# Two-layer block: bidirectional state-space scan with gated mixing, then gated attention

A Trainium2 kernel in Tile, and a series of changes to it. Each change is traced through the code, then its result is given.

The kernel handles 384 tokens as three tiles of 128 with width 2048; layer 0 runs a two-directional state-space scan and a gated mix, and layer 1 runs attention with four key heads and one cached block. Weights arrive as 1024-wide units by DMA, and `split` makes a high and a low `F32R` part on the Scalar and Vector engines, so each step of a wide product is three matmuls, mostly into one of five `mm` banks. Foreground code in `wstat` and `xstat` issues matmuls and calls `tick()`, which advances Python generators that trace the rest of the work between them. `live`, `kept_bank`, `sm_free`, `heads` and `flags` decide when a generator may go on while the program is traced. Tile orders the data dependences and the reuse of slots, and `in_order` links each instruction to the one before it on its engine.

## The inputs

The reference program's inputs, by name, type and shape:

~~~text
x_prompt: float32 [1, 128, 2048]
x_sample: float32 [1, 256, 2048]
state_l0_ssm_fwd: float32 [1, 32, 64, 128]
state_l0_ssm_bwd: float32 [1, 32, 64, 128]
cache_l1_k: float32 [1, 128, 4, 128]
cache_l1_v: float32 [1, 128, 4, 128]
c: float32 [1, 2048]
c_ctx: float32 [2048]
mod_w0: float32 [2048, 6144]
mod_b0: float32 [6144]
norm_pre0: float32 [2048]
norm_post0: float32 [2048]
l0_w_in: float32 [2048, 12352]
l0_v_gain: float32 [2048]
l0_w_s: float32 [16, 128, 128]
l0_b_s: float32 [16, 128]
l0_conv_w: float32 [5, 4096]
l0_conv_b: float32 [4096]
l0_dt_bias: float32 [2, 32]
l0_a_log: float32 [2, 32]
l0_d_skip: float32 [2, 32]
l0_ssm_norm: float32 [2048]
l0_w_out: float32 [4096, 2048]
mod_w1: float32 [2048, 6144]
mod_b1: float32 [6144]
norm_pre1: float32 [2048]
norm_post1: float32 [2048]
l1_w_in: float32 [2048, 5120]
l1_q_norm: float32 [128]
l1_k_norm: float32 [128]
l1_w_out: float32 [2048, 2048]
~~~

## The kernel

This version passes the check below. Parts that the changes do not touch are left out, as marked.

~~~python
from contextlib import ExitStack
import numpy as np
import concourse.bass as bass
import concourse.tile as tile
from concourse import mybir
F32 = mybir.dt.float32
F32R = mybir.dt.float32r
AF = mybir.ActivationFunctionType
ALU = mybir.AluOpType
AX = mybir.AxisListType
PS = bass.MemoryType.PSUM
D = 2048
P = 128
NT = 3
T = NT * P
KC = D // P
EPS = 1e-6
PADW = 2 + P + 2 + 2 * P + 2
UNIT = 1024
RIM = 48
MM = 5
NR = 3
NS = 4
LAT = 0.12
LAT_PE = 0.2
BIG = 2.0 ** 100
TINY = 1.2e-38
SLACK = -2.3
ET = mybir.EngineType
RING = 6
SIDE = {1: (0, 2), 2: (0, 3), 3: (0, 3), 4: (2, 3), 5: (2, 3), 6: (2, 3), 7: (2, 3)}
KEEP = (ET.PE, ET.Activation, ET.DVE, ET.Pool, ET.SP)
class Clock:
    def __init__(self):
        self.at = dict.fromkeys(("PE", "V", "S", "G", "SP", "DMA"), 1.5)
        self.ready, self.used = {}, {}
        self.slots, self.since = {}, {}
    @staticmethod
    def keys(ap):
        lo = ap.offset
        hi = lo + sum((n - 1) * st for st, n in list(ap.ap)[1:])
        return [(ap.name, b) for b in range(lo // 128, hi // 128 + 1)]
    def tile(self, pool, tag, bufs, t):
        now = [x for x in self.slots.get((pool, tag), [])]
        if len(now) == bufs:
            old = min(now, key=lambda x: self.free(x))
            now.remove(old)
            self.since[t.name] = self.free(old)
        self.slots[pool, tag] = now + [t.name]
        return t
    def free(self, name):
        return max([0.0] + [self.used.get((name, b), 0.0) for b in range(64)]
                   + [self.ready.get((name, b), (0.0,))[0] for b in range(64)])
# ... lines 54 to 60 left out
    def last(self, ap, e=None):
        return max([self.when(ap, e=e)] + [self.used.get(k, 0.0) for k in self.keys(ap)])
    @staticmethod
    def size(ap):
        n = 1
        for _, m in list(ap.ap)[1:]:
            n *= m
        return n
# ... lines 69 to 109 left out
class Slots:
    def __init__(self, pool, name, bufs, clock):
        self.pool, self.name, self.bufs, self.clock = pool, name, bufs, clock
    def tile(self, shape, dtype, name, bufs=None):
        t = self.pool.tile(shape, dtype, name=name, **({} if bufs is None else {"bufs": bufs}))
        return self.clock.tile(self.name, name, bufs or self.bufs, t)
class Timed:
    def __init__(self, engine, name, clock):
        self.engine, self.name, self.clock = engine, name, clock
    def __getattr__(self, op):
        f = getattr(self.engine, op)
        def call(*a, **kw):
            i = f(*a, **kw)
            self.clock.note(self.name, op, a, kw)
            return i
        return call
class Pairs:
    def __init__(self, pool):
        self.pool, self.tiles = pool, {}
    def add(self, j):
        if j // 2 not in self.tiles:
            self.tiles[j // 2] = self.pool.tile([P, 2, T], F32R, name=f"r{j // 2}")
    def __getitem__(self, at):
        return self.tiles[at[1] // 2][(at[0], at[1] % 2) + tuple(at[2:])]
def build(tc, A, O):
    nc = tc.nc
    clock = Clock()
    V, S, G, PE, SP = (Timed(e, n, clock) for e, n in (
        (nc.vector, "V"), (nc.scalar, "S"), (nc.gpsimd, "G"), (nc.tensor, "PE"), (nc.sync, "SP")))
    BF16 = mybir.dt.bfloat16
    with ExitStack() as ctx:
        def pool(name, bufs=1, space=None, st=ctx, **kw):
            if space is not None:
                kw["space"] = space
            return Slots(st.enter_context(tc.tile_pool(name=name, bufs=bufs, **kw)), name, bufs, clock)
        const = pool("const")
        edge = pool("edge", 1, side="right")
        edge.tile([P, 120], F32, name="edge")
# ... lines 148 to 158 left out
        def spawn(g):
            gens.append([g, 0.0])
# ... lines 161 to 174 left out
        def until(cond):
            n = 0
            while not cond():
                if not tick():
                    clock.at["PE"] += 0.2
                n += 1
                assert n < 2000
        def drain():
            until(lambda: not gens)
        def has(*f):
            return all(x in flags for x in f)
        def bank():
            until(lambda: live[0] + kept_bank[0] < MM)
            return any_bank()
        def any_bank():
            live[0] += 1
            return mm.tile([P, 512], F32, name="mm")
        def free():
            live[0] -= 1
        def smt():
            until(lambda: sm_free)
            sm_free.remove(min(sm_free))
            return sm.tile([P, 512], F32, name="sm")
        def take():
            while not sm_free or min(sm_free) > clock.at["PE"] + SLACK:
                yield
            return smt()
        def give(ps):
            sm_free.append(clock.last(ps))
        plan = []
        def planned(kind, arr, idx):
            for i in idx:
                plan.append((kind, arr, i))
        state = {"dma": 0, "pre": 0, "next": 0, "ring": 0, "raws": 0, "ahead": RING}
        held = {}
        late = []
        def split(r, h, l):
            S.activation(h, r, AF.Copy)
            V.tensor_sub(l, r, h.bitcast(F32))
        def loads(i):
            while state["dma"] < len(plan):
# ... lines 216 to 222 left out
                else:
# ... lines 224 to 226 left out
                    r = raws.tile([P, UNIT], F32, name="raw")
# ... lines 228 to 234 left out
        def slots(kind):
            if kind != "w":
                ks = kept[kind]
                n = len(ks) - (2 if kind == "k" else 0)
                if 0 <= n < 6:
                    if n % 3 == 0:
                        name = ("hH", "hL", "aH", "aL")[n // 3 + (2 if kind == "k" else 0)]
                        kept[kind, "buf"] = (ah["pool"] if name == "aH" else acts).tile(
# ... lines 243 to 246 left out
            h = spl.tile([P, UNIT], F32R, name="wh")
            l = spl.tile([P, UNIT], F32R, name="wl")
# ... lines 249 to 271 left out
        def unit(want="w"):
# ... lines 273 to 279 left out
            return held.pop(i)
        def wstat(ps, xh, xl, k0=0):
            for uu in range(k0 // 8, 2):
                _, h, l = unit()
                hv = h.rearrange("p (k c) -> p k c", k=8)
                lv = l.rearrange("p (k c) -> p k c", k=8)
                for kk in range(8):
                    k = uu * 8 + kk
                    PE.matmul(ps, hv[:, kk], xh[:, k], start=k == k0, stop=False)
                    PE.matmul(ps, hv[:, kk], xl[:, k], start=False, stop=False)
                    PE.matmul(ps, lv[:, kk], xh[:, k], start=False, stop=k == KC - 1)
                    tick()
        def xstat(pss, xh, xl, tiles=(0, 1, 2), k0=0, k1=KC, again=None):
            for k in range(k0, k1):
                if k % 2 == 0 or k == k0:
                    if again:
                        h, l = kept[again][k // 2]
                        advance(state["next"] - 1)
                    else:
                        h, l = unit()[1:]
                    hv = h.rearrange("p (k c) -> p k c", k=2)
                    lv = l.rearrange("p (k c) -> p k c", k=2)
                kk = k % 2
                for t in tiles:
                    ts = slice(t * P, (t + 1) * P)
                    PE.matmul(pss[t], xh[:, k, ts], hv[:, kk], start=k == 0, stop=False)
                    PE.matmul(pss[t], xh[:, k, ts], lv[:, kk], start=False, stop=False)
                    PE.matmul(pss[t], xl[:, k, ts], hv[:, kk], start=False, stop=k == KC - 1)
                    tick()
# ... lines 309 to 311 left out
        def mixed(arr, idx, extra, every):
            for n, i in enumerate(idx):
                plan.append(("w", arr, i))
                for _ in range(int((n + 1) * every) - int(n * every)):
                    if extra:
                        plan.append(("m",) + extra.pop(0))
# ... lines 318 to 320 left out
        def job(what, kind, arr, idx):
            jobs[len(plan)] = what
            planned(kind, arr, [idx])
        def job_half(n=[0]):
            g, i = half[n[0]]
            n[0] += 1
            job(("half", g, i), "w", "win0", base[g] + 2 * i)
# ... lines 328 to 342 left out
        def plan_group(g, b):
            for i in range(4):
                planned("w", "win0", range(b + 2 * i + ((g, i) in half), b + 2 * i + 2))
# ... lines 346 to 368 left out
        cT = const.tile([P, KC, 2], F32, name="cT")
        SP.dma_start(out=cT, in_=A["cond"])
        scol = const.tile([P, KC, 2], F32, name="scol")
        sel = const.tile([P, 2], F32, name="sel")
        vec = const.tile([P, 12, KC], F32, name="vec")
        cm = const.tile([P, 4, P], F32, name="cm")
# ... lines 375 to 379 left out
        nhalf = const.tile([P, 4], F32, name="nhalf")
        G.memset(nhalf, -0.5)
        modA = [const.tile([P, KC, 2], F32, name=f"modA{l}") for l in range(2)]
        modB = [const.tile([P, KC, 2], F32, name=f"modB{l}") for l in range(2)]
        gcol = const.tile([P, 2, KC], F32, name="gcol")
        acc = const.tile([P, 2, 512], F32, name="acc")
        const.tile([P, RIM], F32, name="rim")
# ... lines 387 to 389 left out
        hH = acts.tile([P, KC, T], F32R, name="hH")
        hL = acts.tile([P, KC, T], F32R, name="hL")
        stx = ExitStack()
        px = pool("px", 1, st=stx, side="right")
        x0 = px.tile([P, NT, D], F32, name="x0")
        early = acts.tile([P, 6, UNIT], F32, name="aL")
# ... lines 396 to 401 left out
        def bc(ap, shape):
            return ap.to_broadcast(shape)
        def rstd(src, n, k=1, eps=EPS):
            t = small.tile([P, 4], F32, name="rs_t")
            r = small.tile([P, 4], F32, name="rs_r")
            V.tensor_scalar(t[:, :k], src, 1.0 / n, eps, op0=ALU.mult, op1=ALU.add)
            G.tensor_tensor(r[:, :k], t[:, :k], nhalf[:, :k], op=ALU.pow)
            return r
        def total(s):
            sr = small.tile([P, 1], F32, name="sr")
            V.tensor_reduce(sr, s, AX.X, ALU.add)
            return rstd(sr, D)
        def cols(n):
            return slice(n * 512, (n + 1) * 512)
        S.activation(scol, cT, AF.Tanh, scale=0.5)
        V.scalar_tensor_tensor(scol, scol, 1.0, cT, op0=ALU.add, op1=ALU.mult)
        V.tensor_scalar_mul(scol, scol, 0.5)
        def fold_mod(layer, j, n, sh, scl):
            b = modb[layer]
            V.tensor_tensor(modB[layer][:, j:j + n], sh, bc(b[:, 0, j:j + n].unsqueeze(2), [P, n, 2]), op=ALU.add)
# ... lines 422 to 425 left out
        def mod_done(layer, blk):
# ... lines 427 to 434 left out
            mr = small.tile([P, 256], F32, name="mr", bufs=1)
# ... lines 436 to 451 left out
            if blk == 11:
# ... lines 453 to 455 left out
                g = small.tile([32, P], F32, name="mr", bufs=1)
# ... lines 457 to 479 left out
        convw = pd.tile([P, 32, 6], F32, name="convw")
        st = ExitStack()
        p0 = pool("p0", 1, st=st)
        xT = p0.tile([P, KC, T], F32, name="xT")
        sc = p0.tile([P, KC, 32], F32, name="sc")
        V.memset(sc, 0.0)
        V.tensor_copy(sc[:, :, 0:2], scol)
        def x_in(t):
            x = x0[:, t]
            if t == 1:
                bs = p0.tile([P, 4, 6], F32, name="bs")
                for q in range(4):
                    V.bn_stats(bs[:, q], x[:, cols(q)])
                ba = small.tile([P, 2], F32, name="ba")
# ... lines 494 to 496 left out
            else:
                ss = small.tile([P, 4], F32, name="ss")
                jk = p0.tile([P, 512], BF16, name="junk")
# ... lines 500 to 514 left out
        def mod_cols(b, rb):
# ... lines 516 to 521 left out
            hb = p0.tile([P, 2, T], F32, name="hb", bufs=1)
# ... lines 523 to 528 left out
            split(hb, hH[:, js], hL[:, js])
        def one(o, wh, wl, k, stop):
            PE.matmul(o, wh, hH[:, k], start=k == 0, stop=False)
            PE.matmul(o, wh, hL[:, k], start=False, stop=False)
            PE.matmul(o, wl, hH[:, k], start=False, stop=stop)
        rows = []
        late_pool = []
        def row(j):
            if not rows:
# ... lines 538 to 541 left out
                rows.extend(late_pool[0].tile([P, 2, T], F32, name=f"r{j}") for j in range(KC // 2))
# ... lines 543 to 548 left out
        def pump():
            while state["dma"] < len(plan):
# ... lines 551 to 559 left out
                else:
# ... lines 561 to 563 left out
                    r = raws.tile([P, UNIT], F32, name="raw")
                SP.dma_start(out=r, in_=A[arr][idx])
                held[n] = [r, None, None]
                state["dma"] += 1
        def product(o, wh, wl, k, stop):
            return k, (wh, wl), lambda: one(o, wh, wl, k, stop)
        def close_w():
            open_w[0] -= 1
        def weights(n):
# ... lines 573 to 578 left out
            h = spl.tile([P, UNIT], F32R, name="wh")
            l = spl.tile([P, UNIT], F32R, name="wl")
# ... lines 581 to 597 left out
                def begin():
                    o.append(smt())
                def later(k):
                    return k, (hv[:, k], lv[:, k]), lambda: one(o[0][:, :T], hv[:, k], lv[:, k], k, k == 7)
                def end():
                    part[what[1:]] = row((12, 8, 6)[what[1] - 1] + what[2])
                    S.activation(part[what[1:]], o[0][:, :T], AF.Copy)
                    give(o[0])
                    close_w()
# ... lines 607 to 621 left out
        def mod_pair(two):
# ... lines 623 to 633 left out
            if u == 6:
                rb[b] = p0.tile([P, 512], F32, name="rb", bufs=1)
# ... lines 636 to 641 left out
        dth = p0.tile([P, KC, 64], F32R, name="dth")
        dtl = p0.tile([P, KC, 64], F32R, name="dtl")
        first, dt_ps = None, None
        while mod_at or w_at or rb or any(queue.values()):
# ... lines 646 to 667 left out
            if what == "x":
                x_transpose(*xts.pop(0))
                if not xts:
                    stx.close()
                    wide = pool("wide", 1, st=stx, side="right").tile([P, 6, UNIT], F32, name="wide")
# ... lines 673 to 691 left out
            else:
# ... lines 693 to 696 left out
                if what == "part" and k == KC - 1 and not queue["part"]:
                    for i in range(4):
# ... lines 699 to 703 left out
                        free()
        assert len(part) == len(half) + 4 and not held.keys() & set(range(phase))
        state["next"] = phase
        st.close()
# ... lines 708 to 711 left out
        aL = acts.tile([P, KC, T], F32R, name="aL")
        yb = pv0.tile([P, NT, 512], F32, name="v0")
        st = ExitStack()
        pw = pool("pw", 1, st=st)
        cumT = pd.tile([64, T], F32, name="cumT")
        bj = pd.tile([P, NT, 64], F32, name="bj")
        wdt = pd.tile([P, NT, 64], F32, name="wdt")
        ec = pd.tile([P, NT, 64], F32, name="ec")
        tot = pd.tile([P, NT, 64], F32, name="tot")
        dsk2 = pd.tile([P, 2, 32], F32, name="dsk2")
        dsk = pd.tile([P, 32], F32, name="dsk")
        arow = pd.tile([P, 64], F32, name="arow")
        dtb = pd.tile([64, 1], F32, name="dtb")
        S.dma_start(out=dsk2, in_=A["dskip"].partition_broadcast(P))
        S.dma_start(out=arow, in_=A["alog"].partition_broadcast(P))
        S.dma_start(out=dtb, in_=A["dtbias"])
        xpad = [pw.tile([P, PADW], F32, name=f"xpad{i}") for i in range(2)]
        for xp in xpad:
            G.memset(xp, 0.0)
        CW = PADW - 4
        def dt_gen():
            V.tensor_tensor(dsk, dsk2[:, 0], dsk2[:, 1], op=ALU.add)
            S.activation(arow, arow, AF.Exp)
            w = pw.tile([64, 4, T], F32, name="EE", bufs=2)
            z, e, u, lg = (w[:, i] for i in range(4))
            w = pw.tile([P, 4, NT, 64], F32, name="EE", bufs=2)
            dtt, da, cum, dm = (w[:, i] for i in range(4))
            eq = pw.tile([64, T], F32, name="tmp", bufs=1)
# ... lines 740 to 760 left out
            for t in range(NT):
                PE.transpose(ps[:, t * 64:(t + 1) * 64], z[:, t * P:(t + 1) * P], ident[0:64, 0:64])
            S.activation(dtt, ps[:, :NT * 64].rearrange("p (a b) -> p a b", a=NT), AF.Copy)
            give(ps)
            V.scalar_tensor_tensor(da, dtt, -1.0, bc(arow.unsqueeze(1), [P, NT, 64]), op0=ALU.mult, op1=ALU.mult)
# ... lines 766 to 779 left out
            for t in range(NT):
                PE.transpose(ps[0:64, t * P:(t + 1) * P], cum[:, t], ident)
            S.activation(cumT, ps[0:64, :T], AF.Copy)
            give(ps)
            SP.dma_start(out=cum_d, in_=cumT)
            flags.add("cum")
            S.activation(wdt, wdt, AF.Exp)
# ... lines 787 to 796 left out
        def conv_gen(g, i, ps):
            ch = (2 * g, 2 * g + 1, 16 + g, 24 + g)[i]
            xp = xpad[i % 2]
            while cvl[0] >= 2:
                yield
            cvl[0] += 1
            while xpl[i % 2] is not None:
                yield
            xpl[i % 2] = i
            for o, cs in ((2, slice(0, P)), (4 + P, slice(P, T))):
# ... lines 807 to 811 left out
                else:
                    S.activation(dst, ps[:, cs], AF.Copy)
            if g > 0:
                free()
            c = pw.tile([P, CW], F32, name="cv", bufs=2)
# ... lines 817 to 822 left out
            yield c
            in_row = g % 2 == 1 and (g < 7 or i < 2)
            before = (6, i) if g == 7 and i > 1 else (5, i + 2) if g == 7 else (g - 2, i)
            while before[0] >= 0 and ("cs", *before) not in flags:
                yield
            if in_row:
                o = row((14 if g == 7 else 12) + i)
            elif i < 2:
                if g not in cs01:
                    cs01[g] = pw.tile([P, 2, T], F32, name="cs01", bufs=1)
                o = cs01[g][:, i]
            else:
                o = pw.tile([P, T], F32, name=f"cs{i}", bufs=1)
# ... lines 836 to 844 left out
        def zs_gen(q, pss):
            yield
            while q > 0 and ("zfree", 2 * q - 1) not in flags:
                yield
            zp = pw.tile([P, NT, 512], F32, name="zs", bufs=1)
# ... lines 850 to 857 left out
        def decay_gen():
            while "cum" not in flags:
                yield
            src = cum_d.rearrange("(d h) t -> h d t", d=2)
            cbs = {}
            def load(n):
                if n < 32:
                    cbs[n] = pw.tile([P, 2, NT, P], F32, name="cb", bufs=4)
                    SP.dma_start(out=cbs[n].rearrange("p d a b -> p d (a b)"), in_=src[n].partition_broadcast(P))
            def mask(n):
                if n < 32:
                    for d in range(2):
                        G.affine_select(cbs[n][:, d], cbs[n][:, d], [[0, NT], [(1, -1)[d], P]], ALU.is_ge, -BIG,
                                        0, (-1, 1)[d])
            def add(n):
                E = Et[n // 4][:, :, n % 4]
                V.tensor_tensor(E, E, cbs.pop(n)[:, 1], op=ALU.add)
                if n % 4 == 3:
                    flags.add(("Eok", n // 4))
            load(0)
            load(1)
            while "dt" not in flags:
                yield
            yield cbs[0]
            mask(0)
            yield (cbs[0], cbs[1])
            for n in range(32):
                g, h = n // 4, n % 4
                if h == 0:
                    while g > 1 and ("E", g - 2, 2) not in flags:
                        yield
                    Et[g] = pw.tile([P, NT, 4, P], F32, name="EE", bufs=2)
# ... lines 890 to 899 left out
            add(31)
        busy = set()
        def ssd_gen():
            for g in range(8):
                hs, hb = slice(4 * g, 4 * g + 4), slice(32 + 4 * g, 36 + 4 * g)
                while not has(*[("conv", g, i) for i in range(4)]):
                    yield
                cs = [cst[g, i] for i in range(4)]
                hm = pw.tile([P, 2, 256], F32, name="hm", bufs=1)
                xb = pw.tile([P, NT, T], F32, name="xb", bufs=1)
                yield (cs[0], cs[1], cs[2])
                for t in range(NT):
                    ps = yield from take()
                    for i in range(3):
                        PE.transpose(ps[:, i * P:(i + 1) * P], cs[i][:, t * P:(t + 1) * P], ident)
                    S.activation(xb[:, t], ps[:, :T], AF.Copy, scale=0.5)
                    give(ps)
                h0 = pw.tile([P, 2, 256], F32, name="h0", bufs=1)
                SP.dma_start(out=h0, in_=A["h0"][g])
                flags.update((("cs", g, 0), ("cs", g, 1)))
                while "dt" not in flags:
                    yield
                def xh(t):
                    return xb[:, t, 0:256].rearrange("p (h c) -> p h c", h=4)
                def xwt(t, d):
                    xw = pw.tile([P, 4, 64], F32, name=f"xw{d}", bufs=1)
                    G.tensor_tensor(xw, xh(t), bc(wdt[:, t, (hs, hb)[d]].unsqueeze(2), [P, 4, 64]), op=ALU.mult)
                    return xw.rearrange("p h c -> p (h c)")
                while g > 1 and ("gated", g - 2) not in flags:
                    yield
                M, ys = {}, {}
                def mk_m(t):
                    while ("Eok", g) not in flags:
                        yield
                    seg = slice(t * P, (t + 1) * P)
# ... lines 935 to 937 left out
                    M[t] = pw.tile([P, 4, P], F32, name="M", bufs=1)
# ... lines 939 to 949 left out
                def off(t):
                    Cf = cs[3][:, t * P:(t + 1) * P]
                    yield hm
                    po = yield from take()
                    PE.matmul(po[:, 0:256], Cf, h0[:, 0] if t == 1 else hm[:, 0], start=True, stop=True)
                    PE.matmul(po[:, 256:512], Cf, hm[:, 1] if t == 1 else h0[:, 1], start=True, stop=True)
                    tmp = pw.tile([P, 2, 256], F32, name="tmp", bufs=1)
                    V.tensor_tensor(tmp.rearrange("p d (h c) -> p d h c", h=4),
                                    po.rearrange("p (d h c) -> p d h c", d=2, h=4),
                                    bc(ec[:, t].rearrange("p (d h) -> p d h", d=2)[:, :, hs].unsqueeze(3),
                                       [P, 2, 4, 64]), op=ALU.mult)
                    give(po)
                    V.tensor_tensor(ys[t], ys[t], tmp[:, 0], op=ALU.add)
                    V.tensor_tensor(ys[t], ys[t], tmp[:, 1], op=ALU.add)
# ... lines 964 to 971 left out
                so = pw.tile([P, 4, P], F32, name="tmp", bufs=1)
                S.activation(so, ps.rearrange("p (a b) -> p a b", a=4), AF.Copy)
                give(ps)
                xw = [xwt(1, 0), xwt(2, 1)]
# ... lines 976 to 980 left out
                for d in range(2):
                    SP.dma_start(out=O[2 + d][g * 256:(g + 1) * 256, :].rearrange("(a p) n -> p a n", p=P),
                                 in_=so[:, 2 * d:2 * d + 2])
                busy.discard("tmp")
# ... lines 985 to 991 left out
                if g == 7:
                    y7 = pw.tile([P, 2, T], F32, name="cs01", bufs=1).rearrange("p a b -> p (a b)")
# ... lines 994 to 1007 left out
        def gate_gen(g, ys):
            while ("zs", g // 2) not in flags:
                yield
            zs = zpt[g // 2][:, :, (g % 2) * 256:(g % 2 + 1) * 256]
            sums = []
            for t in range(NT):
# ... lines 1014 to 1016 left out
                ss = small.tile([P, 4], F32, name="ss")
                while "tmp" in busy:
                    yield
                jk = pw.tile([P, 256], BF16, name="tmp", bufs=1)
# ... lines 1021 to 1047 left out
        def xbc(g):
            for i in range(4):
                ps = bank()
                wstat(ps[:, :T], hH, hL, 8 if (g, i) in half else 0)
                spawn(conv_gen(g, i, ps))
# ... lines 1053 to 1056 left out
        for q in range(1, 4):
            pss = [bank() for _ in range(NT)]
            xstat(pss, hH, hL, k1=8)
            xbc(2 * q)
            xstat(pss, hH, hL, k0=8)
            spawn(zs_gen(q, pss))
            xbc(2 * q + 1)
        v = []
        vst = []
        def v_gen(n, pss):
            yield
            if n == 0:
                while ("ssd", 6) not in flags:
                    yield
                v.append(pv0.tile([P, NT, 512], F32, name="v0"))
# ... lines 1072 to 1078 left out
            if n == 3:
                for t in range(NT):
                    yield
                    ba = small.tile([P, 2], F32, name="ba")
# ... lines 1083 to 1087 left out
        for n in range(4):
            pss = [bank() for _ in range(NT)]
            xstat(pss, hH, hL)
            if n == 1:
# ... lines 1092 to 1094 left out
                st0 = ExitStack()
                po_ = pool("po", 1, st=st0)
                st1 = ExitStack()
                pv_ = pool("pv", 1, st=st1)
                out0 = [po_.tile([P, D], F32, name=f"out0_{t}") for t in range(NT)]
                vst.append(pv_.tile([P, NT, 4, 6], F32, name="vst"))
                v += [pv_.tile([P, NT, 512], F32, name=f"v{m}") for m in range(1, 4)]
            spawn(v_gen(n, pss))
        def b_gen(n, pss):
            yield
            for t in range(NT):
                S.activation(out0[t][:, cols(n)], pss[t], AF.Copy)
                free()
        for n in range(4):
# ... lines 1109 to 1112 left out
        gL = acts.tile([P, KC, T], F32R, name="aL")
        def mix_load(j):
            ws = pv_.tile([P, P], F32, name="ws", bufs=2)
            SP.dma_start(out=ws, in_=A["ws"][j])
            bsr = pv_.tile([P, P], F32, name="bsr", bufs=2)
            SP.dma_start(out=bsr, in_=A["bs"][j:j + 1, :].partition_broadcast(P))
            return ws, bsr
        def mix_gen(j, ws, bsr, pu, pz):
            yield
            ug = pv_.tile([P, T], F32, name="ug")
            S.activation(ug, pu[:, :T], AF.Gelu_apprx_tanh)
            free()
            th = pv_.tile([P, T], F32, name="th")
            S.activation(th, pz[:, :T], AF.Tanh, scale=0.5)
            V.scalar_tensor_tensor(th, th, 1.0, pz[:, :T], op0=ALU.add, op1=ALU.mult)
            free()
            psx = yield from take()
            for t in range(NT):
                PE.matmul(psx[:, t * P:(t + 1) * P], v[j // 4][:, t, (j % 4) * P:(j % 4 + 1) * P], ws,
                          start=True, stop=True)
            sT = pv_.tile([P, NT, P], F32, name="sT")
            V.scalar_tensor_tensor(sT, psx[:, :T].rearrange("p (a b) -> p a b", a=NT), vgain[:, j:j + 1],
                                   bc(bsr.unsqueeze(1), [P, NT, P]), op0=ALU.mult, op1=ALU.add)
            give(psx)
            yield ug
            V.scalar_tensor_tensor(ug, ug, 0.5, sT.rearrange("p a b -> p (a b)"), op0=ALU.mult, op1=ALU.mult)
            V.tensor_tensor(ug, ug, th, op=ALU.mult)
            yield ug
            gH.add(j)
            split(ug, gH[:, j], gL[:, j])
            flags.add(("mix", j))
        nxt = mix_load(0)
# ... lines 1145 to 1150 left out
            pz = bank()
            wstat(pz[:, :T], hH, hL)
            spawn(mix_gen(j, ws, bsr, pu, pz))
        def load_gate(pl, layer, n):
            gn = pl.tile([P, 2, 512], F32, name="gn", bufs=2)
            src = gate_d[layer].rearrange("(c n a) b -> n c (a b)", c=2, n=4)[n]
            SP.dma_start(out=gn, in_=src.partition_broadcast(P))
            return gn
        pss = [bank() for _ in range(NT)]
        until(lambda: has(*[("mix", j) for j in range(14)]))
# ... lines 1161 to 1163 left out
        stv.close()
        pb = pool("pb", 1, st=st0)
        gns = [load_gate(pb, 0, 0)]
        sq = [pb.tile([P, 4], F32, name=f"sq{t}") for t in range(NT)]
        xstat(pss, gH, gL, k0=14)
        def a_out(n, t, ps, fast):
            o = out0[t][:, cols(n)]
            V.tensor_tensor(o, o, ps, op=ALU.add)
            free()
            jk = pb.tile([P, 512], BF16, name="jk", bufs=2)
            S.activation(jk, o, AF.Square, accum_out=sq[t][:, n:n + 1])
            (V if fast else G).tensor_tensor(o, o, gns[n][:, 0 if t == 0 else 1], op=ALU.mult)
        def a_gen(n, pss):
            yield
            gns.append(load_gate(pb, 0, n + 1))
            for t in range(NT):
                a_out(n, t, pss[t], False)
                yield
        spawn(a_gen(0, pss))
# ... lines 1183 to 1187 left out
        s2s = [pb.tile([P, 4], F32, name=f"s2{t}") for t in range(NT)]
        def x_load(t):
            xrs[t] = pb.tile([P, D], F32, name="xr", bufs=2)
            SP.dma_start(out=xrs[t], in_=A["x"][t])
        def x1_gen(t):
            r = total(sq[t])
            yield
            for n in range(4):
                o = out0[t][:, cols(n)]
                V.scalar_tensor_tensor(o, o, r[:, 0:1], xrs[t][:, cols(n)], op0=ALU.mult, op1=ALU.add)
                jk = pb.tile([P, 512], BF16, name="jk", bufs=2)
# ... lines 1199 to 1201 left out
            rr[t] = total(s2s[t])
            SP.dma_start(out=x1_d[t], in_=out0[t])
            flags.add(("x1", t))
        xnT = {}
        def to_x(t, q):
            xn = xnT[t, q] = pb.tile([P, 512], F32, name="xn", bufs=2)
            S.activation(xn, out0[t][:, cols(q)], AF.Copy, scale=rr[t][:, 0:1])
        def to_t(t, q):
            xn = xnT[t, q]
            ps = xnT[t, q] = bank() if q % 2 else smt()
            for i in range(4):
                PE.transpose(ps[:, i * P:(i + 1) * P], xn[:, i * P:(i + 1) * P], ident)
        def to_b(t, q, E):
            c = 0 if t == 0 else 1
            ps = xnT[t, q]
            hb = xnT[t, q] = pb.tile([P, 4, P], F32, name="hb", bufs=2)
            for i in range(4):
# ... lines 1219 to 1228 left out
        def to_h(t, q):
            ts = slice(t * P, (t + 1) * P)
            hb = xnT[t, q]
            js = slice(4 * q, 4 * q + 4)
            S.activation(hH[:, js, ts], hb, AF.Copy)
            G.tensor_sub(hL[:, js, ts], hb, hH[:, js, ts].bitcast(F32))
        x_load(0)
# ... lines 1236 to 1252 left out
        hH = acts.tile([P, KC, T], F32R, name="hH")
        hL = acts.tile([P, KC, T], F32R, name="hL")
# ... lines 1255 to 1299 left out
        def k_norm(pl, t, ps):
            ss = small.tile([P, 4], F32, name="ss")
            jk = pl.tile([P, P], BF16, name="jk", bufs=2 if pl is pb else 1)
            for h in range(4):
                S.activation(jk, ps[:, h * P:(h + 1) * P], AF.Square, accum_out=ss[:, h:h + 1])
            rk[t] = rstd(ss, P, 4)
        ps2 = bank()
        for q in range(4):
            if q > 1:
                k_norm(pb, q - 2, pss[q - 2])
            if q < 3:
                to_b(2, q + 1, V)
# ... lines 1312 to 1321 left out
        oH = ah["pool"].tile([P, KC, T], F32R, name="aH")
        oL = acts.tile([P, KC, T], F32R, name="aL")
        st = ExitStack()
        pk = pool("pk", 1, st=st)
        pa = pool("pa", 1, st=st)
        kT = pk.tile([P, 4, 4 * P], F32, name="kT")
        vv = pk.tile([P, 4, 512], F32, name="vv")
        SP.dma_start(out=kT[:, :, P:2 * P], in_=A["ckT"])
        SP.dma_start(out=vv[:, 1], in_=A["cv"])
        qkn = pk.tile([P, 2, P], F32, name="qkn")
        SP.dma_start(out=qkn, in_=A["qkn"].partition_broadcast(P))
        kq = pa.tile([P, 4, T], F32, name="zs", bufs=2)
        def k_out(t, ps):
            V.tensor_tensor(kq[:, :, t * P:(t + 1) * P], ps.rearrange("p (h c) -> p h c", h=4),
                            bc(rk[t].unsqueeze(2), [P, 4, P]), op=ALU.mult)
            free()
        for t in (0, 1):
            k_out(t, pss[t])
        tab = pk.tile([P, 2, 2, 2, P], F32, name="tab")
        def make_tab():
            rot = pa.tile([P, 2, 2, P], F32, name="of", bufs=1)
            SP.dma_start(out=rot, in_=A["rot"])
            for w in (1, 0):
                G.tensor_tensor(tab[:, w, 0], rot[:, 0], bc(qkn[:, w].unsqueeze(1), [P, 2, P]), op=ALU.mult)
                q4 = qkn[:, w].rearrange("p (a b c) -> p a b c", a=2, b=2)
                for b in range(2):
                    G.tensor_tensor(tab[:, w, 1].rearrange("p t (a b c) -> p t a b c", a=2, b=2)[:, :, :, b],
                                    rot[:, 1].rearrange("p t (a b c) -> p t a b c", a=2, b=2)[:, :, :, b],
                                    bc(q4[:, :, 1 - b].unsqueeze(1), [P, 2, 2, 32]), op=ALU.mult)
                yield
        def rope(q, t, which, dst, flag):
            if t == 0:
                G.tensor_tensor(q, q, bc(qkn[:, which].unsqueeze(1), [P, 4, P]), op=ALU.mult)
                if which == 1:
                    SP.dma_start(out=O[4].rearrange("p (h c) -> p h c", h=4), in_=q)
            else:
                ro = pa.tile([P, 4, 2, 2, 32], F32, name="ro", bufs=1)
                s5 = tab[:, which, 1, t - 1].rearrange("p (a b c) -> p a b c", a=2, b=2)
                for b in range(2):
                    V.tensor_tensor(ro[:, :, :, b], q.rearrange("p h (a b c) -> p h a b c", a=2, b=2)[:, :, :, 1 - b],
                                    bc(s5[:, :, b].unsqueeze(1), [P, 4, 2, 32]), op=ALU.mult)
                G.tensor_tensor(q, q, bc(tab[:, which, 0, t - 1].unsqueeze(1), [P, 4, P]), op=ALU.mult)
                yield q
                V.tensor_tensor(q, q, ro.rearrange("p h a b c -> p h (a b c)"), op=ALU.add)
            yield q
            pt = yield from take()
            for h in range(4):
                PE.transpose(pt[:, h * P:(h + 1) * P], q[:, h], ident)
            o = dst()
            S.activation(o, pt.rearrange("p (h c) -> p h c", h=4), AF.Copy)
            give(pt)
            yield o
            flags.add(flag)
        def k_seq(ps):
            yield
            k_norm(pa, 2, ps)
            yield rk[2]
            k_out(2, ps)
            yield from make_tab()
            yield tab
            for t in range(NT):
                c = 0 if t == 0 else (t + 1) * P
                yield from rope(kq[:, :, t * P:(t + 1) * P], t, 1, lambda: kT[:, :, c:c + P], ("k", t))
            flags.add("k done")
        spawn(k_seq(ps2))
        def v1_gen(pss):
            yield
            for t in range(NT):
                S.activation(vv[:, 0 if t == 0 else t + 1], pss[t], AF.Copy)
                free()
            SP.dma_start(out=O[5], in_=vv[:, 0])
            flags.add("vv")
        pss = [bank() for _ in range(NT)]
        xstat(pss, hH, hL)
# ... lines 1396 to 1398 left out
        def q_gen(g, pss):
            yield
            rq, qs = [], []
            for t in range(NT):
                ss = small.tile([P, 4], F32, name="ss")
                jk = pa.tile([P, P], BF16, name="jk", bufs=1)
# ... lines 1405 to 1407 left out
            for t in range(NT):
                while g > 0 and ("q", g - 1, t) not in flags:
                    yield
                yield rq[t]
                q = pa.tile([P, 4, P], F32, name="qn", bufs=3)
# ... lines 1413 to 1416 left out
            for t in range(NT):
                while g > 0 and ("sc", g - 1, t) not in flags:
                    yield
                def dst():
                    qT[g, t] = pa.tile([P, 4, P], F32, name="qT", bufs=3)
                    return qT[g, t]
                yield from rope(qs[t], t, 0, dst, ("q", g, t))
        def z_gen(g, h, ps):
            yield
            if h == 0:
                while g == 1 and "k done" not in flags:
                    yield
                zst[g] = pa.tile([P, 4, T], F32, name="zs", bufs=2)
            S.activation(zst[g][:, h], ps[:, :T], AF.Tanh, scale=0.5)
            V.scalar_tensor_tensor(zst[g][:, h], zst[g][:, h], 1.0, ps[:, :T], op0=ALU.add, op1=ALU.mult)
            free()
            flags.add(("z", g, h))
        heads, po, done = [0], {}, {}
        def head_gen(g, t, h):
            k0, nk = (0, 1) if t == 0 else (1, 3)
            w = nk * P
            ps = yield from take()
            PE.matmul(ps[:, :w], qT[g, t][:, h], kT[:, g, k0 * P:k0 * P + w], start=True, stop=True)
            if h == 3:
                flags.add(("sc", g, t))
            mx = small.tile([P, 4], F32, name="mx", bufs=6)
            V.reduce_max(mx[:, 0:1], ps[:, :w], AX.X)
            V.tensor_scalar_mul(mx[:, 0:1], mx[:, 0:1], -scale)
            p = pa.tile([P, T], F32, name="p", bufs=3)
            S.activation(p[:, :w], ps[:, :w], AF.Exp, scale=scale, bias=mx[:, 0:1], accum_out=mx[:, 1:2])
            give(ps)
            yield p
            V.reciprocal(mx[:, 2:3], mx[:, 1:2])
            V.tensor_scalar_mul(p[:, :w], p[:, :w], mx[:, 2:3])
            yield p
            pt = yield from take()
            for i in range(nk):
                PE.transpose(pt[:, i * P:(i + 1) * P], p[:, i * P:(i + 1) * P], ident)
            pT = pa.tile([P, 3, P], F32, name="pT", bufs=3)
            S.activation(pT[:, 0:nk], pt[:, :w].rearrange("p (a b) -> p a b", a=nk), AF.Copy)
            give(pt)
            yield pT
            if (g, t) not in po:
                while live[0] >= MM:
                    yield
                po[g, t] = any_bank()
                kept_bank[0] = 0
                done[g, t] = 0
            for i in range(nk):
                PE.matmul(po[g, t][:, h * P:(h + 1) * P], vv[:, k0 + i, g * P:(g + 1) * P], pT[:, i],
                          start=i == 0, stop=i == nk - 1)
            heads[0] -= 1
            done[g, t] += 1
            if done[g, t] == 4:
                while not has(*[("z", g, i) for i in range(4)]):
                    yield
                ts = slice(t * P, (t + 1) * P)
                of = pa.tile([P, 4, P], F32, name="of", bufs=1)
                V.scalar_tensor_tensor(of, po[g, t].rearrange("p (h c) -> p h c", h=4), 0.5,
                                       zst[g][:, :, ts], op0=ALU.mult, op1=ALU.mult)
                free()
                kept_bank[0] = int((3, NT - 1) not in po and all(x == 4 for x in done.values()))
                kept_bank[0] = int((3, NT - 1) not in po and len(po) == sum(x == 4 for x in done.values()))
                split(of, oH[:, 4 * g:4 * g + 4, ts], oL[:, 4 * g:4 * g + 4, ts])
                flags.add(("attn", g, t))
        def attn_gen():
            while not has("vv", ("k", 0), ("k", 1), ("k", 2)):
                yield
            for g in range(4):
                for t in range(NT):
                    while ("q", g, t) not in flags:
                        yield
                    for h in range(4):
                        while heads[0] >= 3:
                            yield
                        heads[0] += 1
                        spawn(head_gen(g, t, h))
                        yield
        spawn(attn_gen())
        kept_bank[0] = 1
        for g in range(4):
            pss = [bank() for _ in range(NT)]
# ... lines 1499 to 1515 left out
        out1 = [pf.tile([P, D], F32, name=f"out1_{t}") for t in range(NT)]
        sq = [pf.tile([P, 4], F32, name=f"sq{t}") for t in range(NT)]
        def o_out(n, t, ps):
            jk = pf.tile([P, 512], BF16, name="jk", bufs=2)
            S.activation(jk, ps, AF.Square, accum_out=sq[t][:, n:n + 1])
            V.tensor_tensor(out1[t][:, cols(n)], ps, gns[n][:, 0 if t == 0 else 1], op=ALU.mult)
            free()
        def o_gen(n, pss, tiles):
            yield
            if n < 3 and len(gns) == n + 1:
                gns.append(load_gate(pf, 1, n + 1))
            for t in tiles:
                o_out(n, t, pss[t])
        xr = [pf.tile([P, D], F32, name=f"xr{t}") for t in range(NT)]
        def finish(t, n, E=V):
# ... lines 1531 to 1533 left out
            dst = O[0] if t == 0 else O[1][(t - 1) * P:t * P, :]
            SP.dma_start(out=dst[:, cols(n)], in_=o)
        def finish_gen(t):
            rr[t] = total(sq[t])
            yield
            for n in range(4):
                finish(t, n)
                yield
        xstat(pss, oH, oL, k0=12)
        spawn(o_gen(0, pss, (0, 1, 2)))
        xstat(psb, oH, oL, (0, 1), k0=12)
        spawn(o_gen(1, psb, (0, 1)))
        ps2 = bank()
# ... lines 1547 to 1569 left out
def in_order(tc):
    last = {}
    for i in tc.nc.cur_bb.bb.instructions:
# ... lines 1573 to 1575 left out
        if e in last:
            tc.add_manual_dep(i, last[e], mybir.DependencyInfo(mybir.DependencyClass.NoSync,
                                                               mybir.DependencyReason.DATA), reason="in_order")
        last[e] = i.name
def _wstat(w, first, n):
    k = w.shape[0] // P
    a = w[:, first:first + n * P].reshape(2, k // 2, P, n, P)
    return np.ascontiguousarray(a.transpose(3, 0, 2, 1, 4)).reshape(n * 2, P, UNIT)
def _xstat(w, first, n, width):
    per = UNIT // width
    k = w.shape[0] // P
    a = w[:, first:first + n * width].reshape(k // per, per, P, n, width)
    return np.ascontiguousarray(a.transpose(3, 0, 2, 1, 4)).reshape(n * (k // per), P, UNIT)
def _cols(v):
    return np.ascontiguousarray(v.reshape(KC, P).T)
def _layout(i):
# ... lines 1592 to 1640 left out
    a["ckT"] = np.ascontiguousarray(f["cache_l1_k"][0].transpose(2, 1, 0))
    a["cv"] = f["cache_l1_v"][0].reshape(P, 512)
    a["qkn"] = np.stack([f["l1_q_norm"], f["l1_k_norm"]])
    n, gw = 256, 64
# ... lines 1645 to 1651 left out
_OUTS = [(P, D), (2 * P, D), (D, P), (D, P), (P, 512), (P, 512)]
def kernel(**inputs):
    import concourse.bacc as _bacc
    from concourse.bass_utils import run_bass_kernel_spmd as _run
    nc = _bacc.Bacc("TRN2", target_bir_lowering=False, num_devices=1, dynamic_dma_scratch_size=4096)
    arrays, ins, outs = {}, {}, []
    for name, a in _layout(inputs).items():
        arrays[f"in_{name}_dram"] = a
        ins[name] = nc.dram_tensor(f"in_{name}_dram", a.shape, mybir.dt.from_np(a.dtype), kind="ExternalInput").ap()
    for i, shape in enumerate(_OUTS):
        outs.append(nc.dram_tensor(f"out_{i}_dram", shape, F32, kind="ExternalOutput").ap())
    with tile.TileContext(nc) as tc:
        build(tc, ins, outs)
    r = _run(nc, [arrays], core_ids=[0])
    got = [r.results[0][f"out_{i}_dram"] for i in range(len(_OUTS))]
    return (got[0].reshape(1, P, D), got[1].reshape(1, 2 * P, D), got[2].reshape(1, 32, 64, P),
            got[3].reshape(1, 32, 64, P), got[4].reshape(1, P, 4, P), got[5].reshape(1, P, 4, P))
~~~

## The check

Each version is built for the chip and then run in the instruction-level simulator with its race detector on. The run must end, and the outputs must be finite and agree with the reference within bounds. A version can fail by a data race (a PSUM bank conflict among them), a semaphore race, a deadlock, NaN or inf, wrong values, a read of memory that it has not written, or a refusal by the build. The simulator fills memory that was never written with NaN and refuses most reads of bytes that still belong to an earlier tile. Tile gives a tile its slot at its first write; tiles of one tag take their slots in the order in which the code first writes them, while other ready work may be reordered; a deadlock over slots is found when the kernel is built.

## Change 1, to the kernel above

~~~diff
--- before.py
+++ after.py
@@ -1487,7 +1487,7 @@
                     while ("q", g, t) not in flags:
                         yield
                     for h in range(4):
-                        while heads[0] >= 3:
+                        while heads[0] >= 2:
                             yield
                         heads[0] += 1
                         spawn(head_gen(g, t, h))
@@ -1653,7 +1653,7 @@
 def kernel(**inputs):
     import concourse.bacc as _bacc
     from concourse.bass_utils import run_bass_kernel_spmd as _run
-    nc = _bacc.Bacc("TRN2", target_bir_lowering=False, num_devices=1, dynamic_dma_scratch_size=4096)
+    nc = _bacc.Bacc("TRN2", target_bir_lowering=False, num_devices=1, dynamic_dma_scratch_size=1024)
     arrays, ins, outs = {}, {}, []
     for name, a in _layout(inputs).items():
         arrays[f"in_{name}_dram"] = a
~~~

The change lowers the number of `head_gen` generators that `attn_gen` lets run at once from three to two, and cuts `dynamic_dma_scratch_size` from 4096 to 1024. Two things are to be checked: whether every DMA of the kernel can be issued with a scratch of 1024, and whether `attn_gen` and `head_gen` still reach every `("attn", g, t)` flag with `heads[0]` held to two.

The printed transfers are `SP.dma_start` and `S.dma_start` calls, and `build` maps `SP` to `nc.sync` and `S` to `nc.scalar`. The Trainium skill, page "DMA: Bandwidth & Descriptors", states that DMAs from these two engines get descriptors from hardware, and that the rings in the SBUF carveout belong to the GpSimd path. These transfers place nothing in the scratch, so 1024 serves them.

`attn_gen` adds one to `heads[0]` per spawn in the order of `g`, `t`, `h`, and `head_gen` subtracts one after its value matmuls. Before that a head waits for an `sm` bank, for its own `p` and `pT`, and at `while live[0] >= MM`. Until the last `po` is opened, `kept_bank[0]` is 1 whenever no `po` is open, and `bank()` then leaves one of five banks free.

None of these waits needs a later head, and the wait on `("z", g, i)` follows the subtraction. Two heads use two of three `p` and `pT` slots. Each group's fourth head brings `done[g, t]` to 4 and adds `("attn", g, t)`.

Verdict: it passes the check.

Result: the version passed the check.

## Change 2, on top of change 1

~~~diff
--- before.py
+++ after.py
@@ -1325,9 +1325,11 @@
         pk = pool("pk", 1, st=st)
         pa = pool("pa", 1, st=st)
         kT = pk.tile([P, 4, 4 * P], F32, name="kT")
-        vv = pk.tile([P, 4, 512], F32, name="vv")
+        vH = pk.tile([P, 4, 512], F32R, name="vH")
+        vL = pk.tile([P, 4, 512], F32R, name="vL")
         SP.dma_start(out=kT[:, :, P:2 * P], in_=A["ckT"])
-        SP.dma_start(out=vv[:, 1], in_=A["cv"])
+        cv = pa.tile([P, 512], F32, name="ro", bufs=1)
+        SP.dma_start(out=cv, in_=A["cv"])
         qkn = pk.tile([P, 2, P], F32, name="qkn")
         SP.dma_start(out=qkn, in_=A["qkn"].partition_broadcast(P))
         kq = pa.tile([P, 4, T], F32, name="zs", bufs=2)
@@ -1387,9 +1389,13 @@
         def v1_gen(pss):
             yield
             for t in range(NT):
-                S.activation(vv[:, 0 if t == 0 else t + 1], pss[t], AF.Copy)
+                b = 0 if t == 0 else t + 1
+                split(pss[t], vH[:, b], vL[:, b])
+                if t == 0:
+                    vo = pa.tile([P, 512], F32, name="of", bufs=1)
+                    S.activation(vo, pss[t], AF.Copy)
+                    SP.dma_start(out=O[5], in_=vo)
                 free()
-            SP.dma_start(out=O[5], in_=vv[:, 0])
             flags.add("vv")
         pss = [bank() for _ in range(NT)]
         xstat(pss, hH, hL)
@@ -1431,7 +1437,7 @@
             V.scalar_tensor_tensor(zst[g][:, h], zst[g][:, h], 1.0, ps[:, :T], op0=ALU.add, op1=ALU.mult)
             free()
             flags.add(("z", g, h))
-        heads, po, done = [0], {}, {}
+        heads, po, done, pTs, over = [0], {}, {}, {}, set()
         def head_gen(g, t, h):
             k0, nk = (0, 1) if t == 0 else (1, 3)
             w = nk * P
@@ -1442,31 +1448,40 @@
             mx = small.tile([P, 4], F32, name="mx", bufs=6)
             V.reduce_max(mx[:, 0:1], ps[:, :w], AX.X)
             V.tensor_scalar_mul(mx[:, 0:1], mx[:, 0:1], -scale)
-            p = pa.tile([P, T], F32, name="p", bufs=3)
+            p = pa.tile([P, T], F32, name="p", bufs=2)
             S.activation(p[:, :w], ps[:, :w], AF.Exp, scale=scale, bias=mx[:, 0:1], accum_out=mx[:, 1:2])
             give(ps)
             yield p
             V.reciprocal(mx[:, 2:3], mx[:, 1:2])
             V.tensor_scalar_mul(p[:, :w], p[:, :w], mx[:, 2:3])
             yield p
+            if (g, t) not in pTs:
+                while pTs:
+                    yield
+                tl = pa.tile([P, 2, 3, 4, P], F32R, name="pT", bufs=1)
+                pTs[g, t] = tl[:, 0], tl[:, 1]
+                done[g, t] = 0
+            pH, pL = pTs[g, t]
             pt = yield from take()
             for i in range(nk):
                 PE.transpose(pt[:, i * P:(i + 1) * P], p[:, i * P:(i + 1) * P], ident)
-            pT = pa.tile([P, 3, P], F32, name="pT", bufs=3)
-            S.activation(pT[:, 0:nk], pt[:, :w].rearrange("p (a b) -> p a b", a=nk), AF.Copy)
+            split(pt[:, :w].rearrange("p (a b) -> p a b", a=nk), pH[:, 0:nk, h], pL[:, 0:nk, h])
             give(pt)
-            yield pT
-            if (g, t) not in po:
+            heads[0] -= 1
+            done[g, t] += 1
+            if done[g, t] == 4:
+                yield (pH[:, 0:nk], pL[:, 0:nk])
                 while live[0] >= MM:
                     yield
                 po[g, t] = any_bank()
                 kept_bank[0] = 0
-                done[g, t] = 0
-            for i in range(nk):
-                PE.matmul(po[g, t][:, h * P:(h + 1) * P], vv[:, k0 + i, g * P:(g + 1) * P], pT[:, i],
-                          start=i == 0, stop=i == nk - 1)
-            heads[0] -= 1
-            done[g, t] += 1
+                for i in range(nk):
+                    mh, ml = (x[:, i].rearrange("p h c -> p (h c)") for x in (pH, pL))
+                    wh, wl = (x[:, k0 + i, g * P:(g + 1) * P] for x in (vH, vL))
+                    PE.matmul(po[g, t], wh, mh, start=i == 0, stop=False)
+                    PE.matmul(po[g, t], wh, ml, start=False, stop=False)
+                    PE.matmul(po[g, t], wl, mh, start=False, stop=i == nk - 1)
+                del pTs[g, t]
             if done[g, t] == 4:
                 while not has(*[("z", g, i) for i in range(4)]):
                     yield
@@ -1475,8 +1490,8 @@
                 V.scalar_tensor_tensor(of, po[g, t].rearrange("p (h c) -> p h c", h=4), 0.5,
                                        zst[g][:, :, ts], op0=ALU.mult, op1=ALU.mult)
                 free()
-                kept_bank[0] = int((3, NT - 1) not in po and all(x == 4 for x in done.values()))
-                kept_bank[0] = int((3, NT - 1) not in po and len(po) == sum(x == 4 for x in done.values()))
+                over.add((g, t))
+                kept_bank[0] = int((3, NT - 1) not in po and len(po) == len(over))
                 split(of, oH[:, 4 * g:4 * g + 4, ts], oL[:, 4 * g:4 * g + 4, ts])
                 flags.add(("attn", g, t))
         def attn_gen():
~~~

The change replaces `vv` by the pair `vH` and `vL`, gathers four heads' split probabilities in one `pT` tile, and runs wide matmuls into `po` when `done[g, t]` reaches four. Two things are to be checked: whether every block of `vH` and `vL` that these matmuls read has been written, and whether heads waiting at `while pTs` leave the earlier group able to finish.

`v1_gen` runs `split(pss[t], vH[:, b], vL[:, b])` with `b = 0 if t == 0 else t + 1`, so its three passes write blocks 0, 2 and 3. Block 1 is the cached block, which the version it starts from loaded into `vv[:, 1]`. That DMA now fills `cv`. `vH` and `vL` are new names, so all their uses stand in the diff, and this `split` is their one writer.

Heads of `t = 0` have `k0, nk = (0, 1)` and read block 0. For `t = 1` the pair is `(1, 3)`, so at `i = 0` the matmul `PE.matmul(po[g, t], wh, mh, start=i == 0, stop=False)` reads `vH[:, 1, 0:128]`, which `vH` never received.

At `while pTs` a head of the next group holds one count and one `p`. The earlier group's last head was admitted before it and, after its own split, needs only a bank to reach `del pTs[g, t]`, so that group finishes. The read of block 1 is refused; on a chip, stale bytes would enter the attention output.

Verdict: it reads memory that it has not written, or goes out of bounds.

Result: the version read memory that it had not written, or went out of bounds.

~~~text
RuntimeError: Attempt to read data for sbuf tensor vH_11412 (id: 1472) accessed memory that's potentially conflicting with
  - out0_1_5927 (line 114, 
~~~

## Change 3, to the kernel above

~~~diff
--- before.py
+++ after.py
@@ -1325,9 +1325,11 @@
         pk = pool("pk", 1, st=st)
         pa = pool("pa", 1, st=st)
         kT = pk.tile([P, 4, 4 * P], F32, name="kT")
-        vv = pk.tile([P, 4, 512], F32, name="vv")
+        vH = pk.tile([P, 4, 512], F32R, name="vH")
+        vL = pk.tile([P, 4, 512], F32R, name="vL")
         SP.dma_start(out=kT[:, :, P:2 * P], in_=A["ckT"])
-        SP.dma_start(out=vv[:, 1], in_=A["cv"])
+        cv = pa.tile([P, 512], F32, name="ro", bufs=1)
+        SP.dma_start(out=cv, in_=A["cv"])
         qkn = pk.tile([P, 2, P], F32, name="qkn")
         SP.dma_start(out=qkn, in_=A["qkn"].partition_broadcast(P))
         kq = pa.tile([P, 4, T], F32, name="zs", bufs=2)
@@ -1377,6 +1379,8 @@
             k_norm(pa, 2, ps)
             yield rk[2]
             k_out(2, ps)
+            yield cv
+            split(cv, vH[:, 1], vL[:, 1])
             yield from make_tab()
             yield tab
             for t in range(NT):
@@ -1387,9 +1391,13 @@
         def v1_gen(pss):
             yield
             for t in range(NT):
-                S.activation(vv[:, 0 if t == 0 else t + 1], pss[t], AF.Copy)
+                b = 0 if t == 0 else t + 1
+                split(pss[t], vH[:, b], vL[:, b])
+                if t == 0:
+                    vo = pa.tile([P, 512], F32, name="pT", bufs=1)
+                    S.activation(vo, pss[t], AF.Copy)
+                    SP.dma_start(out=O[5], in_=vo)
                 free()
-            SP.dma_start(out=O[5], in_=vv[:, 0])
             flags.add("vv")
         pss = [bank() for _ in range(NT)]
         xstat(pss, hH, hL)
@@ -1431,7 +1439,7 @@
             V.scalar_tensor_tensor(zst[g][:, h], zst[g][:, h], 1.0, ps[:, :T], op0=ALU.add, op1=ALU.mult)
             free()
             flags.add(("z", g, h))
-        heads, po, done = [0], {}, {}
+        heads, po, done, pTs, over = [0], {}, {}, {}, set()
         def head_gen(g, t, h):
             k0, nk = (0, 1) if t == 0 else (1, 3)
             w = nk * P
@@ -1442,31 +1450,40 @@
             mx = small.tile([P, 4], F32, name="mx", bufs=6)
             V.reduce_max(mx[:, 0:1], ps[:, :w], AX.X)
             V.tensor_scalar_mul(mx[:, 0:1], mx[:, 0:1], -scale)
-            p = pa.tile([P, T], F32, name="p", bufs=3)
+            p = pa.tile([P, T], F32, name="p", bufs=2)
             S.activation(p[:, :w], ps[:, :w], AF.Exp, scale=scale, bias=mx[:, 0:1], accum_out=mx[:, 1:2])
             give(ps)
             yield p
             V.reciprocal(mx[:, 2:3], mx[:, 1:2])
             V.tensor_scalar_mul(p[:, :w], p[:, :w], mx[:, 2:3])
             yield p
+            if (g, t) not in pTs:
+                while pTs:
+                    yield
+                tl = pa.tile([P, 2, 3, 4, P], F32R, name="pT", bufs=1)
+                pTs[g, t] = tl[:, 0], tl[:, 1]
+                done[g, t] = 0
+            pH, pL = pTs[g, t]
             pt = yield from take()
             for i in range(nk):
                 PE.transpose(pt[:, i * P:(i + 1) * P], p[:, i * P:(i + 1) * P], ident)
-            pT = pa.tile([P, 3, P], F32, name="pT", bufs=3)
-            S.activation(pT[:, 0:nk], pt[:, :w].rearrange("p (a b) -> p a b", a=nk), AF.Copy)
+            split(pt[:, :w].rearrange("p (a b) -> p a b", a=nk), pH[:, 0:nk, h], pL[:, 0:nk, h])
             give(pt)
-            yield pT
-            if (g, t) not in po:
+            heads[0] -= 1
+            done[g, t] += 1
+            if done[g, t] == 4:
+                yield (pH[:, 0:nk], pL[:, 0:nk])
                 while live[0] >= MM:
                     yield
                 po[g, t] = any_bank()
                 kept_bank[0] = 0
-                done[g, t] = 0
-            for i in range(nk):
-                PE.matmul(po[g, t][:, h * P:(h + 1) * P], vv[:, k0 + i, g * P:(g + 1) * P], pT[:, i],
-                          start=i == 0, stop=i == nk - 1)
-            heads[0] -= 1
-            done[g, t] += 1
+                for i in range(nk):
+                    mh, ml = (x[:, i].rearrange("p h c -> p (h c)") for x in (pH, pL))
+                    wh, wl = (x[:, k0 + i, g * P:(g + 1) * P] for x in (vH, vL))
+                    PE.matmul(po[g, t], wh, mh, start=i == 0, stop=False)
+                    PE.matmul(po[g, t], wh, ml, start=False, stop=False)
+                    PE.matmul(po[g, t], wl, mh, start=False, stop=i == nk - 1)
+                del pTs[g, t]
             if done[g, t] == 4:
                 while not has(*[("z", g, i) for i in range(4)]):
                     yield
@@ -1475,8 +1492,8 @@
                 V.scalar_tensor_tensor(of, po[g, t].rearrange("p (h c) -> p h c", h=4), 0.5,
                                        zst[g][:, :, ts], op0=ALU.mult, op1=ALU.mult)
                 free()
-                kept_bank[0] = int((3, NT - 1) not in po and all(x == 4 for x in done.values()))
-                kept_bank[0] = int((3, NT - 1) not in po and len(po) == sum(x == 4 for x in done.values()))
+                over.add((g, t))
+                kept_bank[0] = int((3, NT - 1) not in po and len(po) == len(over))
                 split(of, oH[:, 4 * g:4 * g + 4, ts], oL[:, 4 * g:4 * g + 4, ts])
                 flags.add(("attn", g, t))
         def attn_gen():
@@ -1653,7 +1670,7 @@
 def kernel(**inputs):
     import concourse.bacc as _bacc
     from concourse.bass_utils import run_bass_kernel_spmd as _run
-    nc = _bacc.Bacc("TRN2", target_bir_lowering=False, num_devices=1, dynamic_dma_scratch_size=4096)
+    nc = _bacc.Bacc("TRN2", target_bir_lowering=False, num_devices=1, dynamic_dma_scratch_size=1024)
     arrays, ins, outs = {}, {}, []
     for name, a in _layout(inputs).items():
         arrays[f"in_{name}_dram"] = a
~~~

The change splits values and probabilities into `F32R` pairs, batches four heads per `po` matmul, splits `cv` in `k_seq`, stages `vo` under tag `pT`, and cuts the DMA scratch. Two things are to be checked: whether the reads of `cv` precede every `rope` write to the `ro` slot, and whether three `head_gen` generators can share two `p` slots without a wait cycle through `pTs`.

`cv` takes the single `ro` slot by its DMA. `k_seq` runs `yield cv`, then `split(cv, vH[:, 1], vL[:, 1])`, then `make_tab()`, then its `rope` calls, and the `rope` of `q_gen` reads `tab`, which `make_tab` fills after that split. The reads of `cv` come first, so this slot is freed.

A head holds `p` from its `AF.Exp` until its transposes, across two `yield p`, `while pTs` and `take()`. `heads[0]` falls only after those transposes, and spawns are one `yield` apart, so `while heads[0] >= 3` lets a third head trace its `AF.Exp` while two `p` tiles await their transposes. The tag has `bufs=2`.

`in_order` keeps each engine in traced order. ACT stops at the third `AF.Exp`, with two of two slots held. The transposes that free one stand on PE behind foreground matmuls, which need a new `mm` bank. The five banks wait for readers such as `z_gen`'s `AF.Tanh`, behind that `AF.Exp` on ACT, as are the copies in `split` that free `raw` slots. ACT waits for PE, PE for a bank, and the bank for ACT.

Verdict: it deadlocks.

Result: the version deadlocked.

~~~text
DeadlockException: Deadlock detected!
Tile mm_14350 (needed by I-14351, InstMatmult from kernel.py::122) is waiting for a slot of tag 'mm' (without tag= or offset=, a tile's tag is its name) of pool 'mm' (bufs=5); all of that tag's slots are held by mm_13843, mm_13844, mm_13845, mm_14185, mm_14294.
Tile raw_14299 (needed by I-14300, InstDMACopy from kernel.py::122) is waiting for a slot of tag 'raw' (without tag= or offset=, a tile's tag is its name) of pool 'raws' (bufs=3); all of that tag's slots are held by raw_14148, raw_14190, raw_14250.
Tile p_14280 (needed by I-14281, InstActivation from kernel.py::122) is waiting for a slot of tag 'p' (without tag= or offset=, a tile's tag is its name) of pool 'pa' (bufs=2); all of that tag's slots are held by p_14112, p_14175.
[cut]
~~~

## Change 4, to the kernel above

~~~diff
--- before.py
+++ after.py
@@ -1325,9 +1325,11 @@
         pk = pool("pk", 1, st=st)
         pa = pool("pa", 1, st=st)
         kT = pk.tile([P, 4, 4 * P], F32, name="kT")
-        vv = pk.tile([P, 4, 512], F32, name="vv")
+        vH = pk.tile([P, 4, 512], F32R, name="vH")
+        vL = pk.tile([P, 4, 512], F32R, name="vL")
         SP.dma_start(out=kT[:, :, P:2 * P], in_=A["ckT"])
-        SP.dma_start(out=vv[:, 1], in_=A["cv"])
+        cv = pa.tile([P, 512], F32, name="ro", bufs=1)
+        SP.dma_start(out=cv, in_=A["cv"])
         qkn = pk.tile([P, 2, P], F32, name="qkn")
         SP.dma_start(out=qkn, in_=A["qkn"].partition_broadcast(P))
         kq = pa.tile([P, 4, T], F32, name="zs", bufs=2)
@@ -1386,10 +1388,15 @@
         spawn(k_seq(ps2))
         def v1_gen(pss):
             yield
+            split(cv, vH[:, 1], vL[:, 1])
             for t in range(NT):
-                S.activation(vv[:, 0 if t == 0 else t + 1], pss[t], AF.Copy)
+                b = 0 if t == 0 else t + 1
+                split(pss[t], vH[:, b], vL[:, b])
+                if t == 0:
+                    vo = pa.tile([P, 512], F32, name="of", bufs=1)
+                    S.activation(vo, pss[t], AF.Copy)
+                    SP.dma_start(out=O[5], in_=vo)
                 free()
-            SP.dma_start(out=O[5], in_=vv[:, 0])
             flags.add("vv")
         pss = [bank() for _ in range(NT)]
         xstat(pss, hH, hL)
@@ -1431,7 +1438,7 @@
             V.scalar_tensor_tensor(zst[g][:, h], zst[g][:, h], 1.0, ps[:, :T], op0=ALU.add, op1=ALU.mult)
             free()
             flags.add(("z", g, h))
-        heads, po, done = [0], {}, {}
+        heads, po, done, pTs, over = [0], {}, {}, {}, set()
         def head_gen(g, t, h):
             k0, nk = (0, 1) if t == 0 else (1, 3)
             w = nk * P
@@ -1442,31 +1449,40 @@
             mx = small.tile([P, 4], F32, name="mx", bufs=6)
             V.reduce_max(mx[:, 0:1], ps[:, :w], AX.X)
             V.tensor_scalar_mul(mx[:, 0:1], mx[:, 0:1], -scale)
-            p = pa.tile([P, T], F32, name="p", bufs=3)
+            p = pa.tile([P, T], F32, name="p", bufs=2)
             S.activation(p[:, :w], ps[:, :w], AF.Exp, scale=scale, bias=mx[:, 0:1], accum_out=mx[:, 1:2])
             give(ps)
             yield p
             V.reciprocal(mx[:, 2:3], mx[:, 1:2])
             V.tensor_scalar_mul(p[:, :w], p[:, :w], mx[:, 2:3])
             yield p
+            if (g, t) not in pTs:
+                while pTs:
+                    yield
+                tl = pa.tile([P, 2, 3, 4, P], F32R, name="pT", bufs=1)
+                pTs[g, t] = tl[:, 0], tl[:, 1]
+                done[g, t] = 0
+            pH, pL = pTs[g, t]
             pt = yield from take()
             for i in range(nk):
                 PE.transpose(pt[:, i * P:(i + 1) * P], p[:, i * P:(i + 1) * P], ident)
-            pT = pa.tile([P, 3, P], F32, name="pT", bufs=3)
-            S.activation(pT[:, 0:nk], pt[:, :w].rearrange("p (a b) -> p a b", a=nk), AF.Copy)
+            split(pt[:, :w].rearrange("p (a b) -> p a b", a=nk), pH[:, 0:nk, h], pL[:, 0:nk, h])
             give(pt)
-            yield pT
-            if (g, t) not in po:
+            heads[0] -= 1
+            done[g, t] += 1
+            if done[g, t] == 4:
+                yield (pH[:, 0:nk], pL[:, 0:nk])
                 while live[0] >= MM:
                     yield
                 po[g, t] = any_bank()
                 kept_bank[0] = 0
-                done[g, t] = 0
-            for i in range(nk):
-                PE.matmul(po[g, t][:, h * P:(h + 1) * P], vv[:, k0 + i, g * P:(g + 1) * P], pT[:, i],
-                          start=i == 0, stop=i == nk - 1)
-            heads[0] -= 1
-            done[g, t] += 1
+                for i in range(nk):
+                    mh, ml = (x[:, i].rearrange("p h c -> p (h c)") for x in (pH, pL))
+                    wh, wl = (x[:, k0 + i, g * P:(g + 1) * P] for x in (vH, vL))
+                    PE.matmul(po[g, t], wh, mh, start=i == 0, stop=False)
+                    PE.matmul(po[g, t], wh, ml, start=False, stop=False)
+                    PE.matmul(po[g, t], wl, mh, start=False, stop=i == nk - 1)
+                del pTs[g, t]
             if done[g, t] == 4:
                 while not has(*[("z", g, i) for i in range(4)]):
                     yield
@@ -1475,8 +1491,8 @@
                 V.scalar_tensor_tensor(of, po[g, t].rearrange("p (h c) -> p h c", h=4), 0.5,
                                        zst[g][:, :, ts], op0=ALU.mult, op1=ALU.mult)
                 free()
-                kept_bank[0] = int((3, NT - 1) not in po and all(x == 4 for x in done.values()))
-                kept_bank[0] = int((3, NT - 1) not in po and len(po) == sum(x == 4 for x in done.values()))
+                over.add((g, t))
+                kept_bank[0] = int((3, NT - 1) not in po and len(po) == len(over))
                 split(of, oH[:, 4 * g:4 * g + 4, ts], oL[:, 4 * g:4 * g + 4, ts])
                 flags.add(("attn", g, t))
         def attn_gen():
@@ -1653,7 +1669,7 @@
 def kernel(**inputs):
     import concourse.bacc as _bacc
     from concourse.bass_utils import run_bass_kernel_spmd as _run
-    nc = _bacc.Bacc("TRN2", target_bir_lowering=False, num_devices=1, dynamic_dma_scratch_size=4096)
+    nc = _bacc.Bacc("TRN2", target_bir_lowering=False, num_devices=1, dynamic_dma_scratch_size=1024)
     arrays, ins, outs = {}, {}, []
     for name, a in _layout(inputs).items():
         arrays[f"in_{name}_dram"] = a
~~~

The change splits values and probabilities into `F32R` pairs, batches four heads per `po` matmul, splits `cv` in `v1_gen`, stages `vo` under tag `of`, and cuts the DMA scratch. Two things are to be checked: whether three `head_gen` generators can share two `p` slots without a wait cycle through `pTs`, and whether the reads of `cv` precede every `rope` write to the `ro` slot.

`attn_gen` admits three heads under `while heads[0] >= 3`, and each holds a `p` from its `AF.Exp` to its transposes, across two `yield p` and `while pTs`, while the tag has `bufs=2`. A third `AF.Exp` traced ahead of the first transposes would stop ACT, so this is a fault. But `attn_gen` first waits for `"vv"`, which `v1_gen` adds at its end, and the other place is met before that.

`cv` fills the single `ro` slot. Its readers are the ACT copy and the `V.tensor_sub` of `split(cv, vH[:, 1], vL[:, 1])` in `v1_gen`, which handles the banks that `xstat(pss, hH, hL)` fills. `k_seq` is spawned before that `xstat`, whose 16 × 3 passes call `tick()` 48 times. After seven `yield`s and one `take()`, its `rope` for `t = 1` traces `V.tensor_tensor(ro[:, :, :, b]` ahead of that split.

That write needs the slot that `cv` holds, one of one. `in_order` keeps V in traced order, so V stops there. The `V.tensor_sub` that releases `cv` stands behind it on V. The slot waits for V, and V for the slot.

Verdict: it deadlocks.

Result: the version deadlocked.

~~~text
DeadlockException: Deadlock detected!
Tile ro_11567 (needed by I-11568, InstTensorTensor from kernel.py::122) is waiting for a slot of tag 'ro' (without tag= or offset=, a tile's tag is its name) of pool 'pa' (bufs=1); all of that tag's slots are held by ro_11415.
Tile raw_11581 (needed by I-11582, InstDMACopy from kernel.py::122) is waiting for a slot of tag 'raw' (without tag= or offset=, a tile's tag is its name) of pool 'raws' (bufs=3); all of that tag's slots are held by raw_11497, raw_11521, raw_11553.
If the tiles on a line above must be live at the same time, raise bufs= for their tag or give some of them another tag.
  line 1679, in kernel: with tile.TileContext(nc) as tc:
~~~

## Change 5, on top of change 1

~~~diff
--- before.py
+++ after.py
@@ -1487,7 +1487,7 @@
                     while ("q", g, t) not in flags:
                         yield
                     for h in range(4):
-                        while heads[0] >= 2:
+                        while heads[0] >= 3:
                             yield
                         heads[0] += 1
                         spawn(head_gen(g, t, h))
~~~

The change raises the number of `head_gen` generators that `attn_gen` lets run at once from two to three, and leaves `dynamic_dma_scratch_size` at 1024. Two things are to be checked: whether three heads in flight fit the slots of `p`, `pT`, `mx` and the `sm` banks without a wait cycle, and whether every DMA of the kernel can be issued with a scratch of 1024.

A head takes `p` at its `AF.Exp` and last reads it in its transposes. It takes `pT` at the copy out of `pt` and last reads it in the value matmuls. `heads[0] -= 1` follows both, so at most three heads hold these tiles, against `bufs=3` for `p` and for `pT`. `mx` has six slots for three heads.

A fourth head is admitted only once some head's last reads are traced. The wait for its slot therefore points to earlier instructions, and no engine has to pass the waiting write to release it. For the `sm` banks, `give(ps)` and `give(pt)` come before the next `yield` after their `take()`, so a suspended head holds none. The `po` bank is kept by `kept_bank[0]`, which `bank()` adds to `live[0]` against five.

The printed DMAs are issued through `SP` and `S`, which are `nc.sync` and `nc.scalar`, for plain F32 copies. The Trainium skill, page "DMA: Bandwidth & Descriptors", gives the descriptor rings in SBUF to the GpSimd path only. A scratch of 1024 does not limit these transfers.

Verdict: it passes the check.

Result: the version passed the check.
